# A change to a kernel

A Trainium2 kernel in Tile for eight cores. Each change is traced through the code before it is run; then its result is given, and at the end why.

## The inputs

From the reference program:

~~~python
D_MODEL = 1024
BATCH = 1
SEQ = 1024
DEPTH = 1
MEM_LEN = 256
DIFF_HEADS = 8
DIFF_HEAD_DIM = 64
DIFF_V_DIM = 2 * DIFF_HEAD_DIM
DIFF_QK_WIDTH = DIFF_HEADS * 2 * DIFF_HEAD_DIM
DIFF_WIDTH = DIFF_HEADS * DIFF_V_DIM
CONV_WIDTH = D_MODEL
CONV_K = 3
MEM_HEADS = 4
MEM_HEAD_DIM = 256
MEM_WIDTH = MEM_HEADS * MEM_HEAD_DIM
N_BRANCH = 3
D_FF = 4 * D_MODEL
Q_BLOCK = 128
NORM_EPS = 1e-6
MASK_VALUE = -1e30
SPLIT_SIZES = (DIFF_QK_WIDTH, DIFF_QK_WIDTH, DIFF_WIDTH, 3 * CONV_WIDTH, MEM_WIDTH, N_BRANCH * D_MODEL)
SPLIT_POINTS = tuple(int(v) for v in np.cumsum(SPLIT_SIZES)[:-1])
PROJ_WIDTH = int(sum(SPLIT_SIZES))
kernel_name = "hybrid_diffattn_shortconv_memxattn_block"
_drawn_inputs = setup_float32
def setup_float32(seed: int = 0) -> dict:
    key = jax.random.key(0)
    ks = jax.random.split(key, 26)
    f32 = jnp.float32
    L = DEPTH
    def nrm(k, shape, scale):
        return jax.random.normal(k, shape, f32) * scale
    def gain(k, shape):
        return 1.0 + 0.05 * jax.random.normal(k, shape, f32)
    return {
        'x': nrm(ks[0], (BATCH, SEQ, D_MODEL), 1.0),
        'mem': nrm(ks[1], (BATCH, MEM_LEN, D_MODEL), 1.0),
        'norm_mix_g': gain(ks[2], (L, D_MODEL)),
        'norm_mem_g': gain(ks[3], (L, D_MODEL)),
        'w_in': nrm(ks[4], (L, D_MODEL, PROJ_WIDTH), D_MODEL ** -0.5),
        'b_gate': nrm(ks[5], (L, N_BRANCH * D_MODEL), 0.1),
        'q_norm_g': gain(ks[6], (L, DIFF_HEAD_DIM)),
        'k_norm_g': gain(ks[7], (L, DIFF_HEAD_DIM)),
        'lam_q1': nrm(ks[8], (L, DIFF_HEAD_DIM), 0.1),
        'lam_k1': nrm(ks[9], (L, DIFF_HEAD_DIM), 0.1),
        'lam_q2': nrm(ks[10], (L, DIFF_HEAD_DIM), 0.1),
        'lam_k2': nrm(ks[11], (L, DIFF_HEAD_DIM), 0.1),
        'subln_g': gain(ks[12], (L, DIFF_V_DIM)),
        'w_attn_o': nrm(ks[13], (L, DIFF_WIDTH, D_MODEL), DIFF_WIDTH ** -0.5),
        'conv_w': nrm(ks[14], (L, CONV_K, CONV_WIDTH), CONV_K ** -0.5),
        'w_conv_o': nrm(ks[15], (L, CONV_WIDTH, D_MODEL), CONV_WIDTH ** -0.5),
        'w_mem_kv': nrm(ks[16], (L, D_MODEL, 2 * MEM_WIDTH), D_MODEL ** -0.5),
        'mq_norm_g': gain(ks[17], (L, MEM_HEAD_DIM)),
        'mk_norm_g': gain(ks[18], (L, MEM_HEAD_DIM)),
        'w_mem_o': nrm(ks[19], (L, MEM_WIDTH, D_MODEL), MEM_WIDTH ** -0.5),
        'w_o': nrm(ks[20], (L, D_MODEL, D_MODEL), D_MODEL ** -0.5),
        'norm_mlp_g': gain(ks[21], (L, D_MODEL)),
        'w_mlp_in': nrm(ks[22], (L, D_MODEL, D_FF), D_MODEL ** -0.5),
        'w_mlp_out': nrm(ks[23], (L, D_FF, D_MODEL), D_FF ** -0.5),
    }
def setup_float32(seed=0):
    import zlib
    import numpy as np
    out = dict(_drawn_inputs(seed))
    spreads = {}
    factors = {'norm_mem_g': 8.0,
     'k_norm_g': 2.818,
     'lam_k1': 24.24,
     'lam_q2': 8.0,
     'subln_g': 12.867,
     'mq_norm_g': 8.0,
     'mk_norm_g': 8.0,
     'norm_mlp_g': 3.69}
    for name, (base, spread) in spreads.items():
        noise = np.random.default_rng([zlib.crc32(name.encode()), seed]).standard_normal(out[name].shape)
        drawn = base * np.exp(spread * noise) if base else spread * noise
        out[name] = __import__('jax').numpy.asarray(drawn.astype(out[name].dtype))
    for name, factor in factors.items():
        out[name] = (out[name] * factor).astype(out[name].dtype)
    return out
def setup_inputs():
    return {k: jnp.asarray(v).astype(jnp.bfloat16) for k, v in setup_float32(0).items()}
~~~

## The kernel

This version passes the check below.

~~~python
from concourse import bass, mybir
import concourse.tile as tile
AF = mybir.ActivationFunctionType
ALU = mybir.AluOpType
X = mybir.AxisListType.X
BF = mybir.dt.bfloat16
F32 = mybir.dt.float32
HF = mybir.dt.float16
ALL = ("core_a", "core_b", "hbm")
EPS = 1e-6
def input_shard_spec():
    return {
        "x": (None, ALL, None),
        "conv_w": (None, None, ALL),
    }
def kernel(tc: tile.TileContext, ins: dict, outs: list) -> None:
    nc = tc.nc
    out = outs[0]
    pe, act, dve, pool, sp = nc.tensor, nc.scalar, nc.vector, nc.gpsimd, nc.sync
    pid_s = sp.partition_id()
    pid_p = pool.partition_id()
    from contextlib import ExitStack
    with ExitStack() as es:
        cst = es.enter_context(tc.sbuf_pool(name="cst", bufs=1))
        wbp = es.enter_context(tc.sbuf_pool(name="wbp", bufs=11))
        wrk = es.enter_context(tc.sbuf_pool(name="wrk", bufs=2))
        psS = es.enter_context(tc.psum_pool(name="psS", bufs=2))
        psM = es.enter_context(tc.psum_pool(name="psM", bufs=2))
        psT = es.enter_context(tc.psum_pool(name="psT", bufs=1))
        psO = es.enter_context(tc.psum_pool(name="psO", bufs=1))
        ET = mybir.EngineType
        hT = [cst.tile([128, 8, 4, 128], HF, name=f"hT{i}") for i in range(2)]
        cm = cst.tile([128, 2, 8, 128], HF, name="cm")
        cvA, mmA = cm[:, 0], cm[:, 1]
        atA = cst.tile([128, 8, 128], HF, name="atA")
        gzA = cst.tile([128, 8, 3, 128], HF, name="gzA")
        ces = es.enter_context(ExitStack())
        cc = ces.enter_context(
            tc.collective(
                replica_groups=[list(range(8))],
                shared_outs=[t[:] for t in (*hT, cm, atA, gzA)],
                sems=6,
            )
        )
        def gather(dst, src, sem):
            inc = cc.remote_dma_broadcast_einops(dst, src, remote_sem=sem, repeat="R p f -> S p R f")
            cc.wait_inc(sem, inc, acquire=[dst])
        def a2a(dst, src, sem):
            inc = cc.remote_dma_broadcast_einops(dst, src, remote_sem=sem, rearrange="R P S F -> S P R F")
            cc.wait_inc(sem, inc, acquire=[dst])
        def dep(a, b, why):
            tc.add_manual_dep(a.ins, b.ins.name, mybir.DependencyInfo(mybir.DependencyClass.Sync, mybir.DependencyReason.DATA), reason=why)
        xo = cst.tile([128, 1024], BF, name="xo")
        memx = wbp.tile([128, 2, 1024], BF, name="wb")
        sp.dma_start(out=memx[:], in_=ins["mem"][0].rearrange("(t p) d -> p t d", p=128))
        sp.dma_start(out=xo[:], in_=ins["x"][0])
        act.preload_act_table_set("natural_log_exp_and_others")
        prA = cst.tile([16, 128], BF, name="prA")
        act.dma_start(out=prA[0:8, :], in_=ins["norm_mix_g"][0].rearrange("(j p) -> j p", p=128))
        act.dma_start(out=prA[8:16, :], in_=ins["norm_mem_g"][0].rearrange("(j p) -> j p", p=128))
        NPR = 23
        prB = cst.tile([NPR, 128], BF, name="prB")
        act.dma_start(out=prB[17:19, :], in_=ins["mq_norm_g"][0].rearrange("(j p) -> j p", p=128))
        act.dma_start(out=prB[19:21, :], in_=ins["mk_norm_g"][0].rearrange("(j p) -> j p", p=128))
        for r, n in ((14, "q_norm_g"), (15, "k_norm_g")):
            act.dma_start(out=prB[r:r + 1, :].rearrange("o (c d) -> o c d", c=2), in_=ins[n][0:1, None, :].to_broadcast([1, 2, 64]))
        head = pid_s // 2
        win = ins["w_in"][0].rearrange("(k p) c -> p k c", p=128)
        wkv = ins["w_mem_kv"][0].rearrange("(k p) c -> p k c", p=128)
        w4 = [wbp.tile([128, 4096], BF, name="wb")]
        wm = wbp.tile([128, 2, 8, 256], BF, name="wb")
        wmk, wmv = wm[:, 0], wm[:, 1]
        w4 += [wbp.tile([128, 4096], BF, name="wb") for _ in range(2)]
        wt = {}
        def load_in(n, off, wd, ti, o, col):
            wt[n] = w4[ti][:, o * 1024:(o + wd) * 1024].rearrange("p (k c) -> p k c", k=8)
            return sp.dma_start(out=wt[n], in_=win[:, :, bass.ds(col + off, 128 * wd)])
        c1, c2, c3 = pid_s * 128, head * 256, pid_s * 384
        sp.dma_start(out=wmk, in_=wkv[:, :, bass.ds(head * 256, 256)])
        sp.dma_start(out=wmv, in_=wkv[:, :, bass.ds(head * 256 + 1024, 256)])
        load_in("k", 1024, 1, 0, 0, c1)
        early = [load_in("q", 0, 1, 0, 1, c1), load_in("v", 2048, 1, 0, 2, c1)]
        early += [load_in("xc", 3072, 1, 1, 0, c1), load_in("gc", 5120, 1, 1, 1, c1), load_in("qm", 6144, 2, 1, 2, c2)]
        early += [load_in("g", 7168, 3, 2, 0, c3), load_in("gb", 4096, 1, 2, 3, c1)]
        big = {}
        chain = list(early)
        todo = []
        for n in ("w_mem_o", "w_conv_o", "w_attn_o", "w_o"):
            for i in range(2):
                todo.append(((n, i), ins[n][0].rearrange("(k p) c -> p k c", p=128)[:, i * 4:i * 4 + 4]))
        for i in range(8):
            todo.append((("w1", i), ins["w_mlp_in"][0].rearrange("(k p) c -> p k c", p=128)[:, :, i * 512:i * 512 + 512]))
        for i in range(8):
            todo.append((("w2", i // 4, i % 4), ins["w_mlp_out"][0].rearrange("(k p) c -> p k c", p=128)[:, i % 4 * 8:i % 4 * 8 + 8, i // 4 * 512:i // 4 * 512 + 512]))
        def load_big(*tags, after=None):
            for tag in tags:
                key, src = todo.pop(0)
                t = cst.tile([128, 4096], BF, name=tag) if tag else wbp.tile([128, 4096], BF, name="wb")
                d = sp.dma_start(out=t[:], in_=src)
                dep(d, chain[-2], "few loads in flight")
                if after:
                    dep(d, after, "exchanges first")
                chain.append(d)
                big[key] = t
        onef = cst.tile([128, 128], F32, name="onef")
        dve.memset(onef[:], 1.0)
        ident = cst.tile([128, 128], BF, name="ident")
        pool.affine_select(out=ident[:], in_=onef[:], compare_op=ALU.is_equal, fill=0.0, base=0, pattern=[[-1, 128]], channel_multiplier=1)
        idh = cst.tile([128, 128], HF, name="idh")
        pool.affine_select(out=idh[:], in_=onef[:], compare_op=ALU.is_equal, fill=0.0, base=0, pattern=[[-1, 128]], channel_multiplier=1)
        for r, c, n in ((21, 0, "lam_q1"), (21, 1, "lam_q2"), (22, 0, "lam_k1"), (22, 1, "lam_k2")):
            pool.dma_start(out=prB[r:r + 1, c * 64:c * 64 + 64], in_=ins[n][0:1, :])
        pool.dma_start(out=prB[16:17, :], in_=ins["subln_g"][0].rearrange("(j p) -> j p", p=128))
        pool.dma_start(out=prB[11:14, :], in_=ins["conv_w"][0])
        pool.dma_start(out=prB[3:11, :], in_=ins["norm_mlp_g"][0].rearrange("(j p) -> j p", p=128))
        pool.dma_start(out=prB[0:3, :], in_=ins["b_gate"][0, bass.ds(pid_p * 384, 384)].rearrange("(b c) -> b c", b=3))
        mask = cst.tile([128, 128], BF, name="mask")
        dve.memset(mask[:], 0.0)
        pool.affine_select(out=mask[:], in_=mask[:], compare_op=ALU.is_ge, fill=-1e30, base=0, pattern=[[-1, 128]], channel_multiplier=1)
        o256 = cst.tile([128, 128], HF, name="o256")
        dve.memset(o256[:], 1.0 / 256)
        obd = cst.tile([128, 128], HF, name="obd")
        dve.memset(obd[:], 0.0)
        dve.memset(obd[0:64, 0:64], 1.0 / 64)
        dve.memset(obd[64:128, 64:128], 1.0 / 64)
        o128 = cst.tile([128, 128], HF, name="o128")
        dve.memset(o128[:], 1.0 / 128)
        epst = cst.tile([128, 1], F32, name="epst")
        dve.memset(epst[:], EPS)
        B4 = cst.tile([128, 4, 1024], HF, name="B")
        q0, q1, kn = B4[:, 0], B4[:, 1], B4[:, 2]
        v = B4[:, 3].rearrange("p (a b) -> p a b", a=8)
        pool.memset(q0[64:128, :], 0.0)
        pool.memset(q1[0:64, :], 0.0)
        def rsqrt(dst, src, scale=1.0, bias=None):
            act.activation(out=dst, in_=src, func=AF.Ln, scale=scale, bias=epst[:] if bias is None else bias)
            act.activation(out=dst, in_=dst, func=AF.Exp, scale=-0.5)
        ms = ces.enter_context(ExitStack())
        ms.enter_context(tc.manual_schedule(engines={ET.PE, ET.Activation, ET.DVE}))
        EF = [cst.tile([128, 4, 1024], HF, name=n) for n in "EF"]
        junk = EF[0][:, 0]
        ss = cst.tile([128, 4], F32, name="ss")
        rs = cst.tile([128, 4], F32, name="rs")
        dg = cst.tile([128, 3, 128], HF, name="dg")
        gA = cst.tile([128, 16], F32, name="gA")
        A4 = cst.tile([128, 4, 1024], HF, name="A")
        memT = A4[:, 0:2].rearrange("p a (b c) -> p (a b) c", b=4)
        qmT, sqm = A4[:, 2].rearrange("p (a b) -> p a b", a=2), A4[:, 3].rearrange("p (a b) -> p a b", a=2)
        pw = psM.tile([128, 128], F32, name="pm")
        def warm(n):
            for i in range(n):
                pe.matmul(pw[:], lhsT=o256[:], rhs=o256[:], start=True, stop=True)
        warm(34)
        dve.scalar_tensor_tensor(EF[0][:, 1], memx[:, 0], 1.0, memx[:, 0], ALU.mult, ALU.mult, accum_out=ss[:, 1:2])
        act.activation(out=junk, in_=memx[:, 1], func=AF.Square, accum_out=ss[:, 2:3])
        rsqrt(rs[:, 1:3], ss[:, 1:3], 1.0 / 1024)
        dve.scalar_tensor_tensor(EF[0][:, 2], xo[:], 1.0, xo[:], ALU.mult, ALU.mult, accum_out=ss[:, 0:1])
        rsqrt(rs[:, 0:1], ss[:, 0:1], 1.0 / 1024)
        pt = psM.tile([128, 16], BF, name="pm")
        pe.transpose(pt[:], prA[:], ident[0:16, 0:16])
        xT = cst.tile([128, 8, 128], BF, name="xT")
        px = psO.tile([128, 8, 128], BF, name="po")
        for k in range(8):
            pe.transpose(px[:, k], xo[:, k * 128:k * 128 + 128], ident[:])
        warm(10)
        for t in range(2):
            dve.tensor_scalar(dg[:, 1 + t], ident[:], rs[:, 1 + t:2 + t], None, ALU.mult)
        dve.tensor_scalar(dg[:, 0], ident[:], rs[:, 0:1], None, ALU.mult)
        dve.tensor_copy(gA[:], pt[:])
        dve.tensor_copy(xT[:], px[:])
        mp = []
        for kh in (1, 0):
            pt = psS.tile([128, 4, 256], F32, name="S")
            mp.insert(0, pt)
            for k in range(4):
                for t in range(2):
                    kk = kh * 4 + k
                    pe.matmul(pt[:, k, t * 128:t * 128 + 128], lhsT=memx[:, t, kk * 128:(kk + 1) * 128], rhs=dg[:, 1 + t], start=True, stop=True)
        hTo = cst.tile([128, 8, 128], HF, name="hTo")
        hp = []
        for hf in range(2):
            pt = (psM, psT)[hf].tile([128, 4, 128], F32, name=("pm", "pt")[hf])
            hp.append(pt)
            for j in range(4):
                k = hf * 4 + j
                pe.matmul(pt[:, j], lhsT=xo[:, k * 128:(k + 1) * 128], rhs=dg[:, 0], start=True, stop=True)
        warm(6)
        def own(hf):
            h = dve.tensor_tensor(hTo[:, hf * 4:hf * 4 + 4], hp[hf][:], gA[:, hf * 4:hf * 4 + 4, None].to_broadcast([128, 4, 128]), ALU.mult)
            gather(hT[hf].rearrange("p R k r -> p R (k r)"), hTo[:, hf * 4:hf * 4 + 4].rearrange("p k r -> p (k r)"), cc.sems[hf])
            return h
        own(0)
        for k in (0, 2):
            dve.tensor_tensor(memT[:, k:k + 2], mp[0][:, k:k + 2], gA[:, 8 + k:10 + k, None].to_broadcast([128, 2, 256]), ALU.mult)
        for k in range(4, 8):
            act.mul(memT[:, k], mp[k // 4][:, k % 4], gA[:, 8 + k:9 + k])
        hold = own(1)
        for i, d in enumerate(early):
            dep(d, hold if i < 3 else early[i - 3], "gather first")
        def hrows(k, h0, nR):
            return hT[k // 4][:, h0:h0 + nR, k % 4, :]
        kmT = cst.tile([128, 2, 256], HF, name="kmT")
        sq = wrk.tile([128, 2, 256], HF, name="sqk")
        pk = psO.tile([128, 2, 256], F32, name="po")
        for d in range(2):
            for i, k in enumerate((4, 5, 6, 7, 0, 1, 2, 3)):
                pe.matmul(pk[:, d], lhsT=wmk[:, k, d * 128:d * 128 + 128], rhs=memT[:, k], start=i == 0, stop=i == 7)
        act.activation(out=sq[:], in_=pk[:], func=AF.Square)
        vm = cst.tile([128, 2, 256], HF, name="vm")
        pv = psT.tile([128, 2, 256], F32, name="pt")
        for m in range(2):
            for k in range(8):
                pe.matmul(pv[:, m], lhsT=memT[:, k, m * 128:m * 128 + 128], rhs=wmv[:, k], start=k == 0, stop=k == 7)
        act.copy(vm[:], pv[:])
        gB = cst.tile([128, NPR], F32, name="gB")
        pt = psM.tile([128, NPR], BF, name="pm")
        pe.transpose(pt[:], prB[:], ident[0:NPR, 0:NPR])
        dve.tensor_copy(gB[:], pt[:])
        sm = cst.tile([128, 16], F32, name="sm")
        dve.scalar_tensor_tensor(sm[:, 0:1], gB[:, 14:15], 0.125, gB[:, 15:16], ALU.mult, ALU.mult)
        dve.scalar_tensor_tensor(sm[:, 1:3], gB[:, 17:19], 1.0 / 16, gB[:, 19:21], ALU.mult, ALU.mult)
        dve.tensor_scalar(sm[:, 3:4], gB[:, 16:17], 0.8, None, ALU.mult)
        lp = cst.tile([128, 2], F32, name="lp")
        dve.memset(lp[:], 0.0)
        dve.tensor_tensor(lp[0:64, 0:1], gB[0:64, 21:22], gB[0:64, 22:23], ALU.mult)
        dve.tensor_tensor(lp[64:128, 1:2], gB[64:128, 21:22], gB[64:128, 22:23], ALU.mult)
        pn = psM.tile([128, 256], F32, name="pm")
        for d in range(2):
            pe.matmul(pn[:], lhsT=o256[:], rhs=sq[:, d], start=d == 0, stop=d == 1)
        rk = wrk.tile([128, 256], F32, name="rk")
        rsqrt(rk[:], pn[:])
        for d in range(2):
            dve.scalar_tensor_tensor(kmT[:, d], pk[:, d], sm[:, 1 + d:2 + d], rk[:], ALU.mult, ALU.mult)
        ms.close()
        ms.enter_context(tc.manual_schedule(engines={ET.PE}))
        def proj(p, lhs, h, ks=range(8)):
            for k in ks:
                pe.matmul(p, lhsT=lhs[:, k], rhs=hrows(k, 4 * h, 4), start=k == 0, stop=k == 7)
        pK = psS.tile([128, 2, 512], F32, name="S")
        for kk in (range(0, 4), range(4, 8)):
            for h in range(2):
                proj(pK[:, h], wt["k"], h, kk)
        sk = [wrk.tile([128, 512], HF, name="sqk") for _ in range(2)]
        for h in range(2):
            act.activation(out=sk[h][:], in_=pK[:, h], func=AF.Square)
        pl = psM.tile([128, 2], F32, name="pm")
        pe.matmul(pl[:], lhsT=onef[:], rhs=lp[:], start=True, stop=True)
        act.activation(out=sm[:, 4:6], in_=pl[:], func=AF.Exp)
        dve.scalar_tensor_tensor(sm[:, 6:7], sm[:, 5:6], -0.2, sm[:, 4:5], ALU.add, ALU.subtract)
        nlam = sm[:, 6:7]
        pQ = psS.tile([128, 2, 512], F32, name="S")
        for h in range(2):
            proj(pQ[:, h], wt["q"], h)
        for h in range(2):
            p2 = psM.tile([128, 512], F32, name="pm")
            pe.matmul(p2[:], lhsT=obd[:], rhs=sk[h][:], start=True, stop=True)
            r = wrk.tile([128, 512], F32, name="rk")
            rsqrt(r[:], p2[:])
            dve.scalar_tensor_tensor(kn[:, h * 512:h * 512 + 512], pK[:, h], sm[:, 0:1], r[:], ALU.mult, ALU.mult)
        sk = [wrk.tile([128, 512], HF, name="sqk") for _ in range(2)]
        for h in range(2):
            act.activation(out=sk[h][:], in_=pQ[:, h], func=AF.Square)
        for h in range(2):
            p = (psO if h else psT).tile([128, 4, 128], F32, name="po" if h else "pt")
            for t in range(4):
                for k in range(8):
                    pe.matmul(p[:, t], lhsT=hT[k // 4][:, h * 4 + t, k % 4, :], rhs=wt["v"][:, k], start=k == 0, stop=k == 7)
            act.copy(v[:, h * 4:h * 4 + 4], p[:])
        for g in range(2):
            cs = slice(g * 512, g * 512 + 512)
            p2 = (psT, psM)[g].tile([128, 512], F32, name=("pt", "pm")[g])
            pe.matmul(p2[:], lhsT=obd[:], rhs=sk[g][:], start=True, stop=True)
            r = wrk.tile([128, 512], F32, name="rk")
            rsqrt(r[:], p2[:])
            dve.tensor_tensor(q0[0:64, cs], pQ[0:64, g], r[0:64, :], ALU.mult)
            dve.tensor_tensor(q1[64:128, cs], pQ[64:128, g], r[64:128, :], ALU.mult)
        ms.close()
        load_big(*[None] * 9)
        hTq = cst.tile([128, 8, 8, 64], HF, name="hTq")
        par = pid_p % 2
        for k in range(8):
            pool.tensor_copy(hTq[:, k], hT[k // 4][:, :, k % 4, bass.ds(par * 64, 64)])
        icv = cst.tile([128, 2050], HF, name="icv")
        inner, cv = icv[:, 0:1026], icv[:, 1026:2050]
        dve.memset(inner[:, 0:2], 0.0)
        G4 = cst.tile([128, 4096], HF, name="G")
        gzS = G4[:, 0:3072].rearrange("p (s b r) -> p s b r", s=8, b=3)
        pTm = G4[:, 3072:4096].rearrange("p (m q) -> p m q", m=2)
        cvS = cst.tile([128, 8, 128], HF, name="cvS")
        mmS = cst.tile([128, 8, 2, 64], HF, name="mmS")
        rqm = cst.tile([128, 4], F32, name="rqm")
        xsv = {}
        def f_xc(h):
            p = psM.tile([128, 512], F32, name="pm")
            proj(p[:], wt["xc"], h)
            xsv[h] = wrk.tile([128, 512], HF, name="xs")
            act.copy(xsv[h][:], p[:])
        def f_gc(h):
            p = psM.tile([128, 512], F32, name="pm")
            proj(p[:], wt["gc"], h)
            dve.tensor_tensor(inner[:, 2 + h * 512:514 + h * 512], p[:], xsv[h][:], ALU.mult)
            if h:
                tap = cst.tile([128, 2, 1024], F32, name="tap")
                pool.tensor_scalar(tap[:, 0], inner[:, 0:1024], gB[:, 11:12], None, ALU.mult)
                pool.tensor_scalar(tap[:, 1], inner[:, 1:1025], gB[:, 12:13], None, ALU.mult)
                pool.tensor_tensor(tap[:, 0], tap[:, 0], tap[:, 1], ALU.add)
                pool.tensor_scalar(tap[:, 1], inner[:, 2:1026], gB[:, 13:14], None, ALU.mult)
                pool.tensor_tensor(cv, tap[:, 0], tap[:, 1], ALU.add)
        def f_gb(h):
            p = psM.tile([128, 4, 128], F32, name="pm")
            proj(p.rearrange("p a b -> p (a b)"), wt["gb"], h)
            dve.tensor_tensor(cvS[:, h * 4:h * 4 + 4], p[:], cv[:, h * 512:h * 512 + 512].rearrange("p (a b) -> p a b", a=4), ALU.mult)
            if h:
                a2a(cvA, cvS[:], cc.sems[2])
        def f_g(br, h):
            p = psM.tile([128, 4, 128], F32, name="pm")
            proj(p.rearrange("p a b -> p (a b)"), wt["g"][:, :, br * 128:br * 128 + 128], h)
            act.activation(out=gzS[:, h * 4:h * 4 + 4, br], in_=p[:], func=AF.Identity, bias=gB[:, br:br + 1])
            if br == 2 and h:
                a2a(gzA.rearrange("p s b r -> p s (b r)"), gzS.rearrange("p s b r -> p s (b r)"), cc.sems[5])
        def f_qm(d):
            p = psM.tile([128, 512], F32, name="pm")
            for k in range(8):
                pe.matmul(p[:], lhsT=wt["qm"][:, k, d * 128:d * 128 + 128], rhs=hTq[:, k].rearrange("p a b -> p (a b)"), start=k == 0, stop=k == 7)
            act.activation(out=sqm[:, d], in_=p[:], func=AF.Square)
            dve.tensor_copy(qmT[:, d], p[:])
            if d:
                load_big(None, "hTq")
        pms = {}
        def f_mS(t2):
            if t2 == 0:
                pr = psM.tile([128, 4], F32, name="pm")
                for t in range(4):
                    for d in range(2):
                        pe.matmul(pr[:, t:t + 1], lhsT=sqm[:, d, t * 128:t * 128 + 128], rhs=o256[:, 0:1], start=d == 0, stop=d == 1)
                rsqrt(rqm[:], pr[:])
            S = psM.tile([128, 2, 256], F32, name="pm")
            nm = wrk.tile([128, 2], F32, name="nmm")
            ls = wrk.tile([128, 2], F32, name="lsm")
            for u in range(2):
                t = t2 * 2 + u
                for d in range(2):
                    pe.matmul(S[:, u], lhsT=qmT[:, d, t * 128:t * 128 + 128], rhs=kmT[:, d], start=d == 0, stop=d == 1)
            dve.tensor_reduce(nm[:], S[:], X, ALU.max, negate=True)
            dve.tensor_tensor(nm[:], nm[:], rqm[:, t2 * 2:t2 * 2 + 2], ALU.mult)
            pm = wrk.tile([128, 2, 256], HF, name="pmm")
            for u in range(2):
                t = t2 * 2 + u
                act.activation(out=pm[:, u], in_=S[:, u], func=AF.Exp, scale=rqm[:, t:t + 1], bias=nm[:, u:u + 1], accum_out=ls[:, u:u + 1])
            pms[t2] = pm, ls
        def f_mT(t2):
            pm, ls = pms[t2]
            dve.reciprocal(ls[:], ls[:])
            ptm = psT.tile([128, 2, 2, 128], HF, name="pt")
            for u in range(2):
                dve.tensor_scalar(pm[:, u], pm[:, u], ls[:, u:u + 1], None, ALU.mult)
                for m in range(2):
                    pe.transpose(ptm[:, m, u], pm[:, u, m * 128:m * 128 + 128], idh[:])
            act.copy(pTm[:, :, t2 * 256:t2 * 256 + 256], ptm.rearrange("p m u q -> p m (u q)"))
        def f_mO():
            for e in range(2):
                p = psM.tile([128, 512], F32, name="pm")
                for m in range(2):
                    pe.matmul(p[:], lhsT=vm[:, m, e * 128:e * 128 + 128], rhs=pTm[:, m], start=m == 0, stop=m == 1)
                act.copy(mmS[:, :, e, :], p.rearrange("p (s r) -> p s r", r=64))
            a2a(mmA, mmS.rearrange("p s e r -> p s (e r)"), cc.sems[3])
            load_big("tap", "A")
        F = [(f_xc, 0), (f_gc, 0), (f_xc, 1), (f_gc, 1), (f_qm, 0), (f_qm, 1), (f_g, 0, 0), (f_mS, 0), (f_g, 0, 1), (f_mS, 1), (f_g, 1, 0),
             (f_mT, 0), (f_g, 1, 1), (f_mT, 1), (f_g, 2, 0), (f_mO,), (f_g, 2, 1), (f_gb, 0), (f_gb, 1)]
        plan = {7: (1, 1), 6: (1, 1), 5: (1, 1), 4: (1, 2), 3: (1, 1), 2: (2, 1), 1: (1, 2), 0: (1, 1)}
        assert sum(a + b for a, b in plan.values()) == len(F)
        def fill(n):
            for _ in range(n):
                f, *a = F.pop(0)
                f(*a)
        atS = cst.tile([128, 8, 128], HF, name="atS")
        pos = {}
        def scores(t):
            n = (t + 1) * 128
            m = n - 128
            w = EF[t % 2]
            nm = wrk.tile([128, 2], F32, name="nm")
            ls = wrk.tile([128, 2], F32, name="ls")
            if t < 4:
                S2 = psS.tile([128, 2, 512], F32, name="S")
            for c, qt in enumerate((q0, q1)):
                S = S2[:, c] if t < 4 else psS.tile([128, 1024], F32, name="S")
                lh = qt[:, t * 128:t * 128 + 128]
                for c0 in range(0, m, 512):
                    e = min(m, c0 + 512)
                    pe.matmul(S[:, c0:e], lhsT=lh, rhs=kn[:, c0:e], start=True, stop=True)
                pe.matmul(S[:, m:n], lhsT=lh, rhs=kn[:, m:n], start=True, stop=False)
                pe.matmul(S[:, m:n], lhsT=ident[:], rhs=mask[:], start=False, stop=True)
                if t >= 4:
                    dve.tensor_reduce(nm[:, c:c + 1], S[:, 0:n], X, ALU.max, negate=True)
                    act.activation(out=w[:, c, 0:n], in_=S[:, 0:n], func=AF.Exp, bias=nm[:, c:c + 1], accum_out=ls[:, c:c + 1])
            if t < 4:
                dve.tensor_reduce(nm[:], S2[:, :, 0:n], X, ALU.max, negate=True)
                for c in range(2):
                    act.activation(out=w[:, c, 0:n], in_=S2[:, c, 0:n], func=AF.Exp, bias=nm[:, c:c + 1], accum_out=ls[:, c:c + 1])
            return ls
        def combine(t, ls):
            n = (t + 1) * 128
            w = EF[t % 2]
            dve.reciprocal(ls[:], ls[:])
            dve.tensor_scalar(w[:, 0, 0:n], w[:, 0, 0:n], ls[:, 0:1], None, ALU.mult)
            dve.tensor_scalar(w[:, 1, 0:n], w[:, 1, 0:n], ls[:, 1:2], nlam, ALU.mult, ALU.mult)
            dve.tensor_tensor(w[:, 2, 0:n], w[:, 0, 0:n], w[:, 1, 0:n], ALU.add)
        def flip(t):
            w = EF[t % 2]
            pt = psT.tile([128, 8, 128], HF, name="pt")
            for b in range(t + 1):
                pe.transpose(pt[:, b], w[:, 2, b * 128:b * 128 + 128], idh[:])
            aT = w[:, 3].rearrange("p (a b) -> p a b", a=8)
            if t % 2 == 0:
                act.copy(aT[:, 0:t + 1], pt[:, 0:t + 1])
            else:
                dve.tensor_copy(aT[:, 0:t + 1], pt[:, 0:t + 1])
        def av(t):
            aT = EF[t % 2][:, 3].rearrange("p (a b) -> p a b", a=8)
            if t % 4 == 3:
                pos[t // 4] = psO.tile([128, 4, 128], F32, name="po")
            po = pos[t // 4]
            for b in range(t + 1):
                pe.matmul(po[:, t % 4], lhsT=v[:, b], rhs=aT[:, b], start=b == 0, stop=b == t)
        def subln_sq(t):
            so = wrk.tile([128, 512], HF, name="sqk")
            act.activation(out=so[:], in_=pos[t // 4].rearrange("p a b -> p (a b)"), func=AF.Square)
            return so
        def subln(t, so):
            p2 = psM.tile([128, 512], F32, name="pm")
            pe.matmul(p2[:], lhsT=o128[:], rhs=so[:], start=True, stop=True)
            r = wrk.tile([128, 512], F32, name="rk")
            rsqrt(r[:], p2[:])
            return dve.scalar_tensor_tensor(atS[:, t:t + 4].rearrange("p a b -> p (a b)"), pos[t // 4].rearrange("p a b -> p (a b)"), sm[:, 3:4], r[:], ALU.mult, ALU.mult)
        mmv = mmA.rearrange("p (h b) (e r) -> p h e b r", b=2, e=2)
        def oproj(p, n, src, js):
            for i, j in enumerate(js):
                for k in range(8):
                    w = big[n, k // 4].rearrange("p (k c) -> p k c", k=4)
                    pe.matmul(p[:, i], lhsT=w[:, k % 4, j * 128:j * 128 + 128], rhs=src(k), start=k == 0, stop=k == 7)
        mem_src, conv_src, attn_src = (lambda k: mmv[:, k // 2, k % 2]), (lambda k: cvA[:, k]), (lambda k: atA[:, k])
        so = None
        for t in range(7, -1, -1):
            ls = scores(t)
            fill(plan[t][0])
            if t < 7:
                flip(t + 1)
            fill(plan[t][1])
            if so:
                subln(4, so)
                so = None
            if t < 7:
                av(t + 1)
            if t == 3:
                so = subln_sq(4)
            combine(t, ls)
        ms.enter_context(tc.manual_schedule(engines={ET.PE}))
        flip(0)
        pMm = psS.tile([128, 8, 128], F32, name="S")
        pCv = psS.tile([128, 8, 128], F32, name="S")
        oproj(pMm[:, 0:1], "w_mem_o", mem_src, range(0, 1))
        av(0)
        so = subln_sq(0)
        oproj(pMm[:, 1:4], "w_mem_o", mem_src, range(1, 4))
        last_at = subln(0, so)
        oproj(pMm[:, 4:8], "w_mem_o", mem_src, range(4, 8))
        ms.close()
        a2a(atA[:], atS[:], cc.sems[4])
        load_big(None, None, "hT0", "hT1", "B", "E", "F", after=last_at)
        gate = gzA.rearrange("p s b r -> p (s b) r").rearrange("p (b k) r -> p b k r", b=3)
        for br in (2, 1, 0):
            act.activation(out=gate[:, br], in_=gate[:, br], func=AF.Sigmoid)
        oproj(pCv, "w_conv_o", conv_src, range(8))
        xgT = cst.tile([128, 8, 128], BF, name="hTo")
        gm = gB[:, 3:11]
        dve.tensor_tensor(xgT[:], xT[:], gm[:, :, None].to_broadcast([128, 8, 128]), ALU.mult)
        load_big(None, None)
        mg = cst.tile([128, 8, 128], BF, name="mg")
        dve.tensor_tensor(mg[:], pMm[:], gate[:, 2], ALU.mult)
        tmp = cst.tile([128, 8, 128], BF, name="mmS")
        dve.tensor_tensor(tmp[:], pCv[:], gate[:, 1], ALU.mult)
        dve.tensor_tensor(mg[:], mg[:], tmp[:], ALU.add)
        banks = [(psM, "pm"), (psM, "pm"), (psO, "po"), (psT, "pt")]
        for g in range(4):
            p = banks[g][0].tile([128, 2, 128], F32, name=banks[g][1])
            oproj(p, "w_attn_o", attn_src, (g * 2, g * 2 + 1))
            tmp = wrk.tile([128, 2, 128], BF, name="xs")
            dve.tensor_tensor(tmp[:], p[:], gate[:, 0, g * 2:g * 2 + 2], ALU.mult)
            dve.tensor_tensor(mg[:, g * 2:g * 2 + 2], mg[:, g * 2:g * 2 + 2], tmp[:], ALU.add)
        load_big(None, None)
        x2, x2g, sx, x2r = (cst.tile([128, 8, 128], BF, name=n) for n in ("cvS", "atS", "mmS", "icv"))
        for g in range(4):
            p = banks[g][0].tile([128, 2, 128], F32, name=banks[g][1])
            oproj(p, "w_o", lambda k: mg[:, k], (g * 2, g * 2 + 1))
            for u in range(2):
                j = g * 2 + u
                dve.scalar_tensor_tensor(x2g[:, j], p[:, u], gm[:, j:j + 1], xgT[:, j], ALU.mult, ALU.add)
            dve.tensor_tensor(x2[:, g * 2:g * 2 + 2], p[:], xT[:, g * 2:g * 2 + 2], ALU.add)
        hid = cst.tile([128, 32, 128], BF, name="G")
        for i in range(8):
            w = big["w1", i].rearrange("p (k c) -> p k c", k=8)
            p = psM.tile([128, 4, 128], F32, name="pm")
            for j in range(4):
                for k in range(8):
                    pe.matmul(p[:, j], lhsT=w[:, k, j * 128:j * 128 + 128], rhs=x2g[:, k], start=k == 0, stop=k == 7)
            rl = wrk.tile([128, 4, 128], BF, name="xs")
            act.activation(out=rl[:], in_=p[:], func=AF.Relu)
            dve.tensor_tensor(hid[:, i * 4:i * 4 + 4], rl[:], rl[:], ALU.mult)
            if i == 1:
                act.activation(out=sx[:], in_=x2[:], func=AF.Square)
                pt = psT.tile([128, 8, 128], BF, name="pt")
                for k in range(8):
                    pe.transpose(pt[:, k], x2[:, k], ident[:])
                act.copy(x2r[:], pt[:])
            if i == 2:
                pq = psO.tile([128, 1], F32, name="po")
                for k in range(8):
                    pe.matmul(pq[:], lhsT=sx[:, k], rhs=o256[:, 0:1], start=k == 0, stop=k == 7)
                r2 = cst.tile([128, 1], F32, name="r2")
                dve.tensor_scalar(r2[:], pq[:], 0.25, EPS, ALU.mult, ALU.add)
                dve.reciprocal(r2[:], r2[:])
        x2f = x2r.rearrange("p k c -> p (k c)")
        assert not todo
        oX, oY = cst.tile([128, 2, 8, 256], BF, name="hTq"), cst.tile([128, 2, 8, 256], BF, name="tap")
        outA = [oX[:, 0], oX[:, 1], oY[:, 1, :, 0:128], oY[:, 0], oY[:, 1, :, 128:256]]
        ces.close()
        cc = es.enter_context(
            tc.collective(replica_groups=[list(range(8))], shared_outs=[oX[:], oY[:]], sems=5, stream="fin"))
        orow = cst.tile([128, 1024], BF, name="mg")
        ov = out[0].rearrange("(r p) c -> p r c", p=128)
        for i, (c0, c1) in enumerate(((0, 256), (256, 512), (512, 640), (640, 896), (896, 1024))):
            nh = c0 // 512
            p = psM.tile([128, 512], F32, name="pm")
            for k in range(32):
                w = big["w2", nh, k // 8].rearrange("p (k c) -> p k c", k=8)
                pe.matmul(p[:, 0:c1 - c0], lhsT=hid[:, k], rhs=w[:, k % 8, c0 - nh * 512:c1 - nh * 512], start=k == 0, stop=k == 31)
            dve.scalar_tensor_tensor(orow[:, c0:c1], p[:, 0:c1 - c0], r2[:], x2f[:, c0:c1], ALU.mult, ALU.add)
            gather(outA[i], orow[:, c0:c1], cc.sems[i])
            sp.dma_start(out=ov[:, :, c0:c1], in_=outA[i])
~~~

## The check

Each version is built for the chip and then run in the instruction-level simulator with its race detector on. The run must end, and the outputs must be finite and agree with the reference within bounds. A version can fail by a data race, a semaphore race, a deadlock, NaN or inf, wrong values, a read of memory that it has not written, or a refusal by the build. The simulator fills memory that was never written with NaN and refuses most reads of bytes that still belong to an earlier tile. Tile gives a tile its slot at its first write; tiles of one tag take their slots in the order in which the code first writes them, while other ready work may be reordered; a deadlock over slots is found when the kernel is built.

## Change 1, to the kernel above

~~~diff
--- before.py
+++ after.py
@@ -12,6 +12,7 @@
     return {
         "x": (None, ALL, None),
         "conv_w": (None, None, ALL),
+        "mem": (None, "hbm", None),
     }
 def kernel(tc: tile.TileContext, ins: dict, outs: list) -> None:
     nc = tc.nc
@@ -29,7 +30,8 @@
         psT = es.enter_context(tc.psum_pool(name="psT", bufs=1))
         psO = es.enter_context(tc.psum_pool(name="psO", bufs=1))
         ET = mybir.EngineType
-        hT = [cst.tile([128, 8, 4, 128], HF, name=f"hT{i}") for i in range(2)]
+        hT = [cst.tile([128, 2, 8, 2, 128], HF, name=f"hT{i}") for i in range(2)]
+        kvA = cst.tile([128, 8, 512], HF, name="G")
         cm = cst.tile([128, 2, 8, 128], HF, name="cm")
         cvA, mmA = cm[:, 0], cm[:, 1]
         atA = cst.tile([128, 8, 128], HF, name="atA")
@@ -38,8 +40,8 @@
         cc = ces.enter_context(
             tc.collective(
                 replica_groups=[list(range(8))],
-                shared_outs=[t[:] for t in (*hT, cm, atA, gzA)],
-                sems=6,
+                shared_outs=[t[:] for t in (*hT, kvA, cm, atA, gzA)],
+                sems=9,
             )
         )
         def gather(dst, src, sem):
@@ -51,9 +53,9 @@
         def dep(a, b, why):
             tc.add_manual_dep(a.ins, b.ins.name, mybir.DependencyInfo(mybir.DependencyClass.Sync, mybir.DependencyReason.DATA), reason=why)
         xo = cst.tile([128, 1024], BF, name="xo")
-        memx = wbp.tile([128, 2, 1024], BF, name="wb")
-        sp.dma_start(out=memx[:], in_=ins["mem"][0].rearrange("(t p) d -> p t d", p=128))
+        memx = wbp.tile([128, 1024], BF, name="wb")
         sp.dma_start(out=xo[:], in_=ins["x"][0])
+        sp.dma_start(out=memx[:], in_=ins["mem"][0])
         act.preload_act_table_set("natural_log_exp_and_others")
         prA = cst.tile([16, 128], BF, name="prA")
         act.dma_start(out=prA[0:8, :], in_=ins["norm_mix_g"][0].rearrange("(j p) -> j p", p=128))
@@ -76,10 +78,10 @@
             wt[n] = w4[ti][:, o * 1024:(o + wd) * 1024].rearrange("p (k c) -> p k c", k=8)
             return sp.dma_start(out=wt[n], in_=win[:, :, bass.ds(col + off, 128 * wd)])
         c1, c2, c3 = pid_s * 128, head * 256, pid_s * 384
+        load_in("k", 1024, 1, 0, 0, c1)
         sp.dma_start(out=wmk, in_=wkv[:, :, bass.ds(head * 256, 256)])
-        sp.dma_start(out=wmv, in_=wkv[:, :, bass.ds(head * 256 + 1024, 256)])
-        load_in("k", 1024, 1, 0, 0, c1)
         early = [load_in("q", 0, 1, 0, 1, c1), load_in("v", 2048, 1, 0, 2, c1)]
+        early.append(sp.dma_start(out=wmv, in_=wkv[:, :, bass.ds(head * 256 + 1024, 256)]))
         early += [load_in("xc", 3072, 1, 1, 0, c1), load_in("gc", 5120, 1, 1, 1, c1), load_in("qm", 6144, 2, 1, 2, c2)]
         early += [load_in("g", 7168, 3, 2, 0, c3), load_in("gb", 4096, 1, 2, 3, c1)]
         big = {}
@@ -117,13 +119,13 @@
         mask = cst.tile([128, 128], BF, name="mask")
         dve.memset(mask[:], 0.0)
         pool.affine_select(out=mask[:], in_=mask[:], compare_op=ALU.is_ge, fill=-1e30, base=0, pattern=[[-1, 128]], channel_multiplier=1)
-        o256 = cst.tile([128, 128], HF, name="o256")
+        o256 = cst.tile([128, 128], BF, name="o256")
         dve.memset(o256[:], 1.0 / 256)
-        obd = cst.tile([128, 128], HF, name="obd")
+        obd = cst.tile([128, 128], BF, name="obd")
         dve.memset(obd[:], 0.0)
         dve.memset(obd[0:64, 0:64], 1.0 / 64)
         dve.memset(obd[64:128, 64:128], 1.0 / 64)
-        o128 = cst.tile([128, 128], HF, name="o128")
+        o128 = cst.tile([128, 128], BF, name="o128")
         dve.memset(o128[:], 1.0 / 128)
         epst = cst.tile([128, 1], F32, name="epst")
         dve.memset(epst[:], EPS)
@@ -144,18 +146,19 @@
         dg = cst.tile([128, 3, 128], HF, name="dg")
         gA = cst.tile([128, 16], F32, name="gA")
         A4 = cst.tile([128, 4, 1024], HF, name="A")
-        memT = A4[:, 0:2].rearrange("p a (b c) -> p (a b) c", b=4)
-        qmT, sqm = A4[:, 2].rearrange("p (a b) -> p a b", a=2), A4[:, 3].rearrange("p (a b) -> p a b", a=2)
+        memT = A4[:, 0].rearrange("p (b c) -> p b c", b=8)
+        qmT, sqm = A4[:, 2].rearrange("p (a b) -> p a b", a=2), A4[:, 3].bitcast(BF).rearrange("p (a b) -> p a b", a=2)
         pw = psM.tile([128, 128], F32, name="pm")
         def warm(n):
             for i in range(n):
                 pe.matmul(pw[:], lhsT=o256[:], rhs=o256[:], start=True, stop=True)
-        warm(34)
-        dve.scalar_tensor_tensor(EF[0][:, 1], memx[:, 0], 1.0, memx[:, 0], ALU.mult, ALU.mult, accum_out=ss[:, 1:2])
-        act.activation(out=junk, in_=memx[:, 1], func=AF.Square, accum_out=ss[:, 2:3])
-        rsqrt(rs[:, 1:3], ss[:, 1:3], 1.0 / 1024)
-        dve.scalar_tensor_tensor(EF[0][:, 2], xo[:], 1.0, xo[:], ALU.mult, ALU.mult, accum_out=ss[:, 0:1])
-        rsqrt(rs[:, 0:1], ss[:, 0:1], 1.0 / 1024)
+        warm(24)
+        dve.scalar_tensor_tensor(EF[0][:, 1, 0:512], xo[:, 0:512], 1.0, xo[:, 0:512], ALU.mult, ALU.mult, accum_out=ss[:, 0:1])
+        act.activation(out=junk[:, 0:512], in_=xo[:, 512:1024], func=AF.Square, accum_out=ss[:, 1:2])
+        dve.tensor_scalar(ss[:, 2:3], ss[:, 0:1], 1.0 / 1024, EPS, ALU.mult, ALU.add)
+        rsqrt(rs[:, 0:1], ss[:, 1:2], 1.0 / 1024, ss[:, 2:3])
+        act.activation(out=junk, in_=memx[:], func=AF.Square, accum_out=ss[:, 3:4])
+        rsqrt(rs[:, 1:2], ss[:, 3:4], 1.0 / 1024)
         pt = psM.tile([128, 16], BF, name="pm")
         pe.transpose(pt[:], prA[:], ident[0:16, 0:16])
         xT = cst.tile([128, 8, 128], BF, name="xT")
@@ -163,19 +166,8 @@
         for k in range(8):
             pe.transpose(px[:, k], xo[:, k * 128:k * 128 + 128], ident[:])
         warm(10)
-        for t in range(2):
-            dve.tensor_scalar(dg[:, 1 + t], ident[:], rs[:, 1 + t:2 + t], None, ALU.mult)
+        dve.tensor_copy(gA[:], pt[:])
         dve.tensor_scalar(dg[:, 0], ident[:], rs[:, 0:1], None, ALU.mult)
-        dve.tensor_copy(gA[:], pt[:])
-        dve.tensor_copy(xT[:], px[:])
-        mp = []
-        for kh in (1, 0):
-            pt = psS.tile([128, 4, 256], F32, name="S")
-            mp.insert(0, pt)
-            for k in range(4):
-                for t in range(2):
-                    kk = kh * 4 + k
-                    pe.matmul(pt[:, k, t * 128:t * 128 + 128], lhsT=memx[:, t, kk * 128:(kk + 1) * 128], rhs=dg[:, 1 + t], start=True, stop=True)
         hTo = cst.tile([128, 8, 128], HF, name="hTo")
         hp = []
         for hf in range(2):
@@ -185,35 +177,34 @@
                 k = hf * 4 + j
                 pe.matmul(pt[:, j], lhsT=xo[:, k * 128:(k + 1) * 128], rhs=dg[:, 0], start=True, stop=True)
         warm(6)
-        def own(hf):
-            h = dve.tensor_tensor(hTo[:, hf * 4:hf * 4 + 4], hp[hf][:], gA[:, hf * 4:hf * 4 + 4, None].to_broadcast([128, 4, 128]), ALU.mult)
-            gather(hT[hf].rearrange("p R k r -> p R (k r)"), hTo[:, hf * 4:hf * 4 + 4].rearrange("p k r -> p (k r)"), cc.sems[hf])
+        def own(c):
+            h = dve.tensor_tensor(hTo[:, c * 2:c * 2 + 2], hp[c // 2][:, c % 2 * 2:c % 2 * 2 + 2], gA[:, c * 2:c * 2 + 2, None].to_broadcast([128, 2, 128]), ALU.mult)
+            gather(hT[c // 2][:, c % 2].rearrange("p R k r -> p R (k r)"), hTo[:, c * 2:c * 2 + 2].rearrange("p k r -> p (k r)"), cc.sems[(0, 1, 6, 7)[c]])
             return h
-        own(0)
-        for k in (0, 2):
-            dve.tensor_tensor(memT[:, k:k + 2], mp[0][:, k:k + 2], gA[:, 8 + k:10 + k, None].to_broadcast([128, 2, 256]), ALU.mult)
+        holds = [own(0), own(1)]
+        dve.tensor_scalar(dg[:, 1], ident[:], rs[:, 1:2], None, ALU.mult)
+        mp = psS.tile([128, 8, 128], F32, name="S")
+        for k in range(8):
+            pe.matmul(mp[:, k], lhsT=memx[:, k * 128:(k + 1) * 128], rhs=dg[:, 1], start=True, stop=True)
+        warm(6)
+        holds += [own(2), own(3)]
+        dve.tensor_tensor(memT[:, 0:4], mp[:, 0:4], gA[:, 8:12, None].to_broadcast([128, 4, 128]), ALU.mult)
         for k in range(4, 8):
-            act.mul(memT[:, k], mp[k // 4][:, k % 4], gA[:, 8 + k:9 + k])
-        hold = own(1)
+            act.mul(memT[:, k], mp[:, k], gA[:, 8 + k:9 + k])
+        dve.tensor_copy(xT[:], px[:])
         for i, d in enumerate(early):
-            dep(d, hold if i < 3 else early[i - 3], "gather first")
+            dep(d, holds[0] if i == 0 else holds[3] if i < 3 else early[i - 3], "gather first")
         def hrows(k, h0, nR):
-            return hT[k // 4][:, h0:h0 + nR, k % 4, :]
-        kmT = cst.tile([128, 2, 256], HF, name="kmT")
-        sq = wrk.tile([128, 2, 256], HF, name="sqk")
-        pk = psO.tile([128, 2, 256], F32, name="po")
+            return hT[k // 4][:, k // 2 % 2, h0:h0 + nR, k % 2, :]
+        kvS = cst.tile([128, 512], HF, name="kvS")
+        sq = wrk.tile([128, 2, 128], BF, name="sqk")
+        pk = psM.tile([128, 2, 128], F32, name="pm")
         for d in range(2):
             for i, k in enumerate((4, 5, 6, 7, 0, 1, 2, 3)):
                 pe.matmul(pk[:, d], lhsT=wmk[:, k, d * 128:d * 128 + 128], rhs=memT[:, k], start=i == 0, stop=i == 7)
         act.activation(out=sq[:], in_=pk[:], func=AF.Square)
-        vm = cst.tile([128, 2, 256], HF, name="vm")
-        pv = psT.tile([128, 2, 256], F32, name="pt")
-        for m in range(2):
-            for k in range(8):
-                pe.matmul(pv[:, m], lhsT=memT[:, k, m * 128:m * 128 + 128], rhs=wmv[:, k], start=k == 0, stop=k == 7)
-        act.copy(vm[:], pv[:])
         gB = cst.tile([128, NPR], F32, name="gB")
-        pt = psM.tile([128, NPR], BF, name="pm")
+        pt = psO.tile([128, NPR], BF, name="po")
         pe.transpose(pt[:], prB[:], ident[0:NPR, 0:NPR])
         dve.tensor_copy(gB[:], pt[:])
         sm = cst.tile([128, 16], F32, name="sm")
@@ -224,48 +215,50 @@
         dve.memset(lp[:], 0.0)
         dve.tensor_tensor(lp[0:64, 0:1], gB[0:64, 21:22], gB[0:64, 22:23], ALU.mult)
         dve.tensor_tensor(lp[64:128, 1:2], gB[64:128, 21:22], gB[64:128, 22:23], ALU.mult)
-        pn = psM.tile([128, 256], F32, name="pm")
+        pK = psS.tile([128, 2, 512], F32, name="S")
+        pQ = psS.tile([128, 2, 512], F32, name="S")
+        def qk(c, ns):
+            for p, n in ns:
+                for h in range(2):
+                    for k in (c * 2, c * 2 + 1):
+                        pe.matmul(p[:, h], lhsT=wt[n][:, k], rhs=hrows(k, 4 * h, 4), start=k == 0, stop=k == 7)
+        qk(0, ((pK, "k"),))
+        pn = psM.tile([128, 128], F32, name="pm")
         for d in range(2):
             pe.matmul(pn[:], lhsT=o256[:], rhs=sq[:, d], start=d == 0, stop=d == 1)
-        rk = wrk.tile([128, 256], F32, name="rk")
+        rk = wrk.tile([128, 128], F32, name="rk")
         rsqrt(rk[:], pn[:])
         for d in range(2):
-            dve.scalar_tensor_tensor(kmT[:, d], pk[:, d], sm[:, 1 + d:2 + d], rk[:], ALU.mult, ALU.mult)
+            dve.scalar_tensor_tensor(kvS[:, d * 128:d * 128 + 128], pk[:, d], sm[:, 1 + d:2 + d], rk[:], ALU.mult, ALU.mult)
         ms.close()
         ms.enter_context(tc.manual_schedule(engines={ET.PE}))
         def proj(p, lhs, h, ks=range(8)):
             for k in ks:
                 pe.matmul(p, lhsT=lhs[:, k], rhs=hrows(k, 4 * h, 4), start=k == 0, stop=k == 7)
-        pK = psS.tile([128, 2, 512], F32, name="S")
-        for kk in (range(0, 4), range(4, 8)):
+        qk(0, ((pQ, "q"),))
+        for c in range(1, 4):
+            qk(c, ((pK, "k"), (pQ, "q")))
+        def squares(p):
+            sk = [wrk.tile([128, 512], BF, name="sqk") for _ in range(2)]
             for h in range(2):
-                proj(pK[:, h], wt["k"], h, kk)
-        sk = [wrk.tile([128, 512], HF, name="sqk") for _ in range(2)]
-        for h in range(2):
-            act.activation(out=sk[h][:], in_=pK[:, h], func=AF.Square)
-        pl = psM.tile([128, 2], F32, name="pm")
-        pe.matmul(pl[:], lhsT=onef[:], rhs=lp[:], start=True, stop=True)
-        act.activation(out=sm[:, 4:6], in_=pl[:], func=AF.Exp)
-        dve.scalar_tensor_tensor(sm[:, 6:7], sm[:, 5:6], -0.2, sm[:, 4:5], ALU.add, ALU.subtract)
-        nlam = sm[:, 6:7]
-        pQ = psS.tile([128, 2, 512], F32, name="S")
-        for h in range(2):
-            proj(pQ[:, h], wt["q"], h)
+                act.activation(out=sk[h][:], in_=p[:, h], func=AF.Square)
+            return sk
+        def vproj(h):
+            p = (psO if h else psT).tile([128, 4, 128], F32, name="po" if h else "pt")
+            for t in range(4):
+                for k in range(8):
+                    pe.matmul(p[:, t], lhsT=hrows(k, h * 4 + t, 1).rearrange("p a r -> p (a r)"), rhs=wt["v"][:, k], start=k == 0, stop=k == 7)
+            act.copy(v[:, h * 4:h * 4 + 4], p[:])
+        sk = squares(pK)
+        vproj(0)
         for h in range(2):
             p2 = psM.tile([128, 512], F32, name="pm")
             pe.matmul(p2[:], lhsT=obd[:], rhs=sk[h][:], start=True, stop=True)
             r = wrk.tile([128, 512], F32, name="rk")
             rsqrt(r[:], p2[:])
             dve.scalar_tensor_tensor(kn[:, h * 512:h * 512 + 512], pK[:, h], sm[:, 0:1], r[:], ALU.mult, ALU.mult)
-        sk = [wrk.tile([128, 512], HF, name="sqk") for _ in range(2)]
-        for h in range(2):
-            act.activation(out=sk[h][:], in_=pQ[:, h], func=AF.Square)
-        for h in range(2):
-            p = (psO if h else psT).tile([128, 4, 128], F32, name="po" if h else "pt")
-            for t in range(4):
-                for k in range(8):
-                    pe.matmul(p[:, t], lhsT=hT[k // 4][:, h * 4 + t, k % 4, :], rhs=wt["v"][:, k], start=k == 0, stop=k == 7)
-            act.copy(v[:, h * 4:h * 4 + 4], p[:])
+        sk = squares(pQ)
+        vproj(1)
         for g in range(2):
             cs = slice(g * 512, g * 512 + 512)
             p2 = (psT, psM)[g].tile([128, 512], F32, name=("pt", "pm")[g])
@@ -274,12 +267,27 @@
             rsqrt(r[:], p2[:])
             dve.tensor_tensor(q0[0:64, cs], pQ[0:64, g], r[0:64, :], ALU.mult)
             dve.tensor_tensor(q1[64:128, cs], pQ[64:128, g], r[64:128, :], ALU.mult)
+        pv = psM.tile([128, 256], F32, name="pm")
+        for k in range(8):
+            pe.matmul(pv[:], lhsT=memT[:, k], rhs=wmv[:, k], start=k == 0, stop=k == 7)
+        dve.tensor_copy(kvS[:, 256:512], pv[:])
+        gather(kvA[:], kvS[:], cc.sems[8])
+        pl = psM.tile([128, 2], F32, name="pm")
+        pe.matmul(pl[:], lhsT=onef[:], rhs=lp[:], start=True, stop=True)
+        act.activation(out=sm[:, 4:6], in_=pl[:], func=AF.Exp)
+        dve.scalar_tensor_tensor(sm[:, 6:7], sm[:, 5:6], -0.2, sm[:, 4:5], ALU.add, ALU.subtract)
+        nlam = sm[:, 6:7]
         ms.close()
         load_big(*[None] * 9)
         hTq = cst.tile([128, 8, 8, 64], HF, name="hTq")
         par = pid_p % 2
         for k in range(8):
-            pool.tensor_copy(hTq[:, k], hT[k // 4][:, :, k % 4, bass.ds(par * 64, 64)])
+            pool.tensor_copy(hTq[:, k], hT[k // 4][:, k // 2 % 2, :, k % 2, bass.ds(par * 64, 64)])
+        kmT = cst.tile([128, 2, 256], HF, name="kmT")
+        vm = cst.tile([128, 2, 256], HF, name="vm")
+        pair = kvA[:, bass.ds(pid_p // 2 * 2, 2)]
+        pool.tensor_copy(kmT.rearrange("p d (a m) -> p a d m", a=2), pair[:, :, 0:256].rearrange("p a (d m) -> p a d m", d=2))
+        pool.tensor_copy(vm[:], pair[:, :, 256:512])
         icv = cst.tile([128, 2050], HF, name="icv")
         inner, cv = icv[:, 0:1026], icv[:, 1026:2050]
         dve.memset(inner[:, 0:2], 0.0)
@@ -424,7 +432,7 @@
             for b in range(t + 1):
                 pe.matmul(po[:, t % 4], lhsT=v[:, b], rhs=aT[:, b], start=b == 0, stop=b == t)
         def subln_sq(t):
-            so = wrk.tile([128, 512], HF, name="sqk")
+            so = wrk.tile([128, 512], BF, name="sqk")
             act.activation(out=so[:], in_=pos[t // 4].rearrange("p a b -> p (a b)"), func=AF.Square)
             return so
         def subln(t, so):
~~~

### Trace

1. The hunks in order.
- `"mem": (None, "hbm", None)` shards the memory rows.
- `hT` becomes [128,2,8,2,128]; `kvA` [128,8,512] joins tag "G"; it becomes a shared output; `sems=9`.
- `memx` shrinks to [128,1024] and loads after `xo`.
- k loads before `wmk`; `wmv` joins `early`.
- `o256`, `obd`, `o128`, the squares and `sqm` (by bitcast) become BF.
- `memT` is [128,8,128]; the norm statistics are rewritten.
- `own` runs in four chunks; `mp` is one "S" tile.
- `kvS` is new; `pk` moves to "pm", the `prB` transpose to "po".
- K and Q are accumulated per chunk; v projections are interleaved with norms.
- `pv`, the kv gather and `pl` move late; `kmT` and `vm` are copied from `kvA`.

2. Does the mem shard have 128 rows, and do the two cores of a pair hold different halves? `x` is split over all three axes in the order core_a, core_b, hbm, and the gather puts rank R at sequence block R, so hbm is the minor axis. With eight cores and three axes, two per axis gives 256/2 = 128 rows, which fits `memx`, and pid % 2 then selects the half. The axis sizes are not printed. Core 5 has head 5//2 = 2 and reads `bass.ds(pid_p // 2 * 2, 2)`, which is ranks 4 and 5, both of head 2. Swapped halves would be harmless, because keys and values would swap together.

3. Chunk indices. `own(c)` sends k = 2c, 2c+1 to `hT[c // 2][:, c % 2]`. `hrows` reads `hT[k // 4][:, k // 2 % 2, ..., k % 2, :]`. For k=0 both give (0,0,0); for k=5, c=2 gives (1,0) with inner 1; for k=7, c=3 gives (1,1) with inner 1. The `hTq` copy uses the same indices and yields [128,8,64]. Semaphores are (0,1,6,7) for h, 2 to 5 as before, and 8 for kv: nine distinct ones, each met by one gather.

4. Statistics. `ss[:, 0:1]` holds half the sum of squares of x; `ss[:, 2:3]` is that over 1024 plus EPS; the Ln adds `ss[:, 1:2]`/1024 with this as bias. That is the full mean plus EPS. `ss[:, 3:4]` feeds `rs[:, 1:2]`. Every column read has a writer earlier in the code. `dg[:, 2]` is left unwritten and unread, as is `A4[:, 1]`.

5. Can the three fixed queues block each other? DVE: statistics, `gA`, `dg0`, own 0 and 1, `dg1`, own 2 and 3, memT, `xT`, `gB`. ACT: square of x, rsqrt, square of mem, rsqrt, four muls, square of `pk`. PE: warm, transposes, `hp`, `mp`, `pk`, `prB` transpose, K chunk 0, `pn`. `hp` needs `dg0`, which needs the ACT and DVE statistics. `mp` needs `dg1`, which stands after own 0 and 1, which need `hp`, earlier on PE. `pk` needs memT, from `mp`. `gB` needs the `prB` transpose, which needs the slot of `px`, freed by `xT` just before it on DVE. No cycle appears.

6. PSUM slots. "pm" has two: `pw`, then `pt`, then `hp[0]` in the slot of `pt` after `gA`. `pw` lives to the second `warm(6)`; `pk` and `pn` then take slots freed by the last warm matmul and own(1). "S": `mp`, `pK`, then `pQ` after memT is read out of `mp`; PE has already waited for memT at `pk`. "pt": `hp[1]`, then vproj(0) after own(3), then `p2` after the v copy. "po": `px`, `prB` transpose, vproj(1). Each release stands before the need.

7. Do open accumulation groups share a zero region? The Trainium skill's PSUM page says a starting matmul clears the written bits of its whole 2 KiB bank in the quadrants that it writes. `pK[:, 0]` and `pK[:, 1]` are 512 fp32 each, one bank apiece, and `pQ` has two other banks. Chunk 0 starts each at k=0, chunks 1 and 2 add, k=7 ends it. In `pk` the d=0 group ends before d=1 starts. That is clean.

8. "sqk" has two slots: `sq`, two for K, two for Q. `sq` is read by `pn` before the K squares are needed. The K squares are read by `p2` before vproj(1), and the Q squares are consumed only after it. The PE order therefore never needs a Q square before the K pair is released. "rk" tiles are freed by DVE in turn.

9. kv layout. `kvS[:, d*128+m]` holds key dimension block d; the copy maps p a d m into `kmT[p, d, a*128+m]`. Columns 256 to 511 hold value rows m, and `vm[:, a]` receives them, matching `vm[:, m, e*128...]` against `pTm[:, m]`. These Pool operands are all SBUF, with partitions in dim 0. `pv` is moved out by DVE, so Pool never touches PSUM.

10. `kvA` and `G4` share one slot of 8192 bytes. Could a late remote write hit `gzS`? `gather` waits for the full increment of semaphore 8 before the Pool copies read `kvA`. Tile withholds the slot from `f_g` until those copies finish, and the code writes `kvA` to nobody a second time. All eight contributions have landed by then. `hT0` is likewise reclaimed before `ces.close()`.

11. Loads. Two entries of `early` wait on `holds[3]`, q on `holds[0]`; none of the owns needs q, v or `wmv`. k and `wmk` carry no such edge. `wmv` is read at `pv`, long after. "wb": five tiles plus nine make fourteen on eleven slots, so three must be freed: `memx`, the k/q/v tile and `wm`. All three have had their last reader placed on PE before `load_big`, and `hTq` adds no further demand.

12. Space, in bytes. Eleven "wb" 90112; hT 16384; G 8192; cm, atA, gzA, xo 14336; eight 256-byte tiles and `onef` 2560; B, E, F, A 32768; dg 768; xT, hTo 4096; kmT, vm 2048; hTq, tap 16384; icv padded 4128; cvS, mmS, atS, mg 8192; kvS 1024; small cst tiles about 416; `wrk` 10496. The sum is 211904. The Trainium skill's SBUF page gives about 208 KiB usable, 212992 bytes. About 1 KiB is left, so it fits.

13. Numbers. 1/64, 1/128 and 1/256 are exact in BF. Each squared element is rounded by at most about 0.4 percent, and 64 to 256 of them are averaged, so the norms move far less. BF also removes the fp16 overflow limit. `sqm` is written and read under the same bitcast, two bytes each.

14. `pl` moves after `pv`; `sm[:, 6:7]` is first read in `combine`, later in the code. `lp` is fully memset and then written.

15. Nothing found stands as a fault. The riskiest new access is the remote write into `kvA` on tag "G", closed by the wait inside `gather(kvA[:], kvS[:], cc.sems[8])` and the Pool reads ahead of `G4`. The remaining doubts are the size of the hbm axis and the thin space margin. The forecast is a pass.

Verdict before the run: it passes the check (chance of passing: 83 in 100).

### Result

The version passed the check.

## Why change 1 passed

A near version read memory that it had not written, or went out of bounds:

~~~text
concourse.bass_interp.WorkerFailure: Worker process crashed during simulation: 1 (exit code 1), 2 (exit code 1), 3 (exit code 1), 4 (exit code 1), 5 (exit code 1), 6 (exit code 1), 7 (exit code 1), 8 (exit code 1)
Worker 1 raised RuntimeError: Attempt to read data for sbuf tensor dg_193 (id: 33) accessed memory that's uninitialized
(The other workers' errors are in this exception's `raised`, and on stderr.)
~~~

From that version to this one:

~~~diff
--- before.py
+++ after.py
@@ -178,8 +178,4 @@
                 pe.matmul(pt[:, j], lhsT=xo[:, k * 128:(k + 1) * 128], rhs=dg[:, 0], start=True, stop=True)
         warm(6)
-        mp = psS.tile([128, 8, 128], F32, name="S")
-        for k in range(8):
-            pe.matmul(mp[:, k], lhsT=memx[:, k * 128:(k + 1) * 128], rhs=dg[:, 1], start=True, stop=True)
-        warm(6)
         def own(c):
             h = dve.tensor_tensor(hTo[:, c * 2:c * 2 + 2], hp[c // 2][:, c % 2 * 2:c % 2 * 2 + 2], gA[:, c * 2:c * 2 + 2, None].to_broadcast([128, 2, 128]), ALU.mult)
@@ -188,4 +184,8 @@
         holds = [own(0), own(1)]
         dve.tensor_scalar(dg[:, 1], ident[:], rs[:, 1:2], None, ALU.mult)
+        mp = psS.tile([128, 8, 128], F32, name="S")
+        for k in range(8):
+            pe.matmul(mp[:, k], lhsT=memx[:, k * 128:(k + 1) * 128], rhs=dg[:, 1], start=True, stop=True)
+        warm(6)
         holds += [own(2), own(3)]
         dve.tensor_tensor(memT[:, 0:4], mp[:, 0:4], gA[:, 8:12, None].to_broadcast([128, 4, 128]), ALU.mult)
~~~

The place that broke in the near version was the scale matrix for the memory rows. `mp` is built by `pe.matmul(mp[:, k], ..., rhs=dg[:, 1], ...)`, and `dg[:, 1]` has a single writer, `dve.tensor_scalar(dg[:, 1], ident[:], rs[:, 1:2], None, ALU.mult)`. In the passing version that writer stands before the loop over `mp`, so Tile, which tracks read-after-write through the order of tile accesses, makes the matmuls wait for it.

The near version placed the same loop above `holds = [own(0), own(1)]` and so above the writer. A read traced before any write has no writer to wait for; moreover PE and DVE are there under `manual_schedule`. The message fits: "Attempt to read data for sbuf tensor dg_193 ... accessed memory that's uninitialized", printed for worker 1, while all eight workers crashed. It names the tensor and not the column. It must be column 1: `dg[:, 0]` is written before `hp` reads it, `dg[:, 2]` is never read, and the shown difference only moves the block.

The deciding rule comes from the code order together with Tile's tracking of accesses; the message shows its breach.

The original kernel wrote `dg[:, 1 + t]` in a DVE loop ahead of its `mp` loop.

On a chip. No chip run of this version is shown, and a pass in the simulator leaves that open.

The trace in hindsight. Steps 4 and 5 carry the deciding fact: `dg[:, 2]` is unread, and `mp` needs `dg1`, whose writer follows own 0 and 1. Step 5 used it only against a cycle, and step 15 ranked `kvA` as riskiest instead.

Step 3 is false in "each met by one gather": semaphores 0, 1, 6, 7 and 8 serve five gathers, and 2 to 5 serve four `a2a` calls.

Step 10 is false in "`gather` waits": `cc.wait_inc` only declares the count, and the later Pool copies of the acquired `kvA` wait. Its conclusion stands. Step 15 repeats the error in "closed by the wait inside" `gather`: the call itself holds nothing, and it is the Pool reads of `kvA` that wait.

The space sum recounts to 211904, leaving about 900 bytes. Step 2 assumed an hbm axis of two; the pass settles that doubt and the space margin.

To carry over. When a change moves a matmul block past the small DVE writes that feed it, check in code order that each slice it reads, here `dg[:, 1]`, is written above the first read.
